# A change to a kernel

A Trainium2 kernel in raw Bass. Each change is traced through the code before it is run; then its result is given, and at the end why.

## The inputs

From the reference program:

~~~python
D_MODEL = 1024
BATCH = 1
SEQ = 256
DEPTH = 1
D_MIX = D_MODEL
D_POOL = D_MIX // 2
D_ATTN = D_MIX - D_POOL
POOL_WINDOWS = (2, 4, 8, 16)
N_POOL_GROUPS = len(POOL_WINDOWS)
POOL_GROUP_DIM = D_POOL // N_POOL_GROUPS
HEAD_DIM = 64
N_HEADS = D_ATTN // HEAD_DIM
DILATION_PAIRS = ((128, 1), (512, 4), (2048, 16))
Q_BLOCK = 128
D_PROJ_IN = D_POOL + 3 * D_ATTN
D_FF = 2816
N_MOD = 9
EPS = 1e-6
DEPTH_2 = 2
N_MIXERS = 2
N_HEADS_2 = D_MODEL // HEAD_DIM
MIX_WIDTH = N_HEADS_2 * HEAD_DIM
N_KV_A = max(1, N_HEADS_2 // 8)
N_KV_B = max(1, N_HEADS_2 // 4)
WINDOW = 128
MOBA_BLOCK = 256
MOBA_TOPK = 3
MOBA_Q_CHUNK = 16
ROPE_THETA = 10000.0
NORM_EPS = 1e-5
NEG = -1e30
N_LAYERS_A = (DEPTH_2 + 1) // 2
N_LAYERS_B = DEPTH_2 // 2
IN_A = 2 * MIX_WIDTH + 2 * N_KV_A * HEAD_DIM
IN_B = 2 * MIX_WIDTH + 2 * N_KV_B * HEAD_DIM
_drawn_inputs = setup_inputs
def setup_inputs(seed=0):
    out = dict(first_inputs(seed))
    for name, value in second_inputs(seed + 1).items():
        if name != "x":
            out[name + "_2"] = value
    return out
def setup_inputs(seed=0):
    import zlib
    import numpy as np
    out = dict(_drawn_inputs(seed))
    spreads = {}
    factors = {'b_ada': 2.69,
     'g_ffn1': 7.367,
     'g_mix': 4.872,
     'pool_scale': 5.284,
     'g_ffn2': 7.279,
     'norm_g_2': 8.0,
     'sinks_a_2': 5.317,
     'final_g_2': 2.943}
    for name, (base, spread) in spreads.items():
        noise = np.random.default_rng([zlib.crc32(name.encode()), seed]).standard_normal(out[name].shape)
        drawn = base * np.exp(spread * noise) if base else spread * noise
        out[name] = jnp.asarray(drawn.astype(out[name].dtype))
    for name, factor in factors.items():
        out[name] = (out[name] * factor).astype(out[name].dtype)
    return out
~~~

## The kernel

This version passes the check below. Parts that the changes do not touch are left out, as marked.

~~~python
from contextlib import ExitStack
import numpy as np
import concourse.bass as bass
from concourse import mybir
F32 = mybir.dt.float32
F32R = mybir.dt.float32r
ALU = mybir.AluOpType
ACT = mybir.ActivationFunctionType
AX_X = mybir.AxisListType.X
P = 128
S = 256
D = 1024
# ... lines 13 to 17 left out
NS = 3
# ... lines 19 to 48 left out
        w = 2 ** (g + 1)
        out[:, C_COUNT + 16 * g:C_COUNT + 16 * (g + 1)] = w / np.minimum(np.arange(16) + 1, w)
    return out
MIX_NORM = {"pool": 1, "window": 4, "causal": 5}
STAT = {4: 3, 5: 4}
def mixer_plan():
    u, p, r, h, g, y, z = 3 * FB, 0, 0, 0, 0, 0, 0
    mods = 20
    plans = {}
    for name in ("pool", "window", "causal"):
        steps = []
# ... lines 60 to 86 stand in the diff
                    y += 1
                else:
# ... lines 89 to 95 stand in the diff
                h += 4
            elif kind == "MOD":
                st["h"] = h
            elif kind == "TPV":
# ... lines 100 to 109 stand in the diff
            steps.append(st)
        for st, after in zip(steps, steps[1:]):
            st["next"] = after
        if name == "pool":
            u += 3 * FB
        plans[name] = steps
    assert u == 3 * FB + 12 + 3 * FB + 13 + 14
    return plans, u
PLANS, UNITS = mixer_plan()
BY_ROWS = range(19, 32)
ADA_SLOT = {a: 1 if 9 <= a < 19 else a % 2 for a in range(MOD_START, MOD_UNITS)}
ADA_SLOT.update({a: (0, 2, 1)[(a - 19) % 3] for a in BY_ROWS})
# ... lines 122 to 132 left out
RESIDUAL = {1: 0, 2: 1, 3: 2, 5: 3}
def build(nc, x, c, w_ada, b_ada, g_ffn1, w1_gate, w1_up, w1_down, g_mix, w_in, w_pool, pool_scale, w_out,
          g_ffn2, w2_gate, w2_up, w2_down, g_final, norm_g_2, w_in_a_2, sinks_a_2, w_in_b_2, w_out_2,
          final_g_2, shape_consts, out):
    with ExitStack() as ctx:
        def sb(name, shape, dt=F32):
            return ctx.enter_context(nc.sbuf_tensor(name, shape, dt))
        def sem(name):
            return ctx.enter_context(nc.semaphore(name))
        raw = sb("raw", [P, NS, UNIT])
        whi = sb("whi", [P, NS, UNIT], F32R)
        wlo = sb("wlo", [P, NS, UNIT], F32R)
# ... lines 145 to 158 left out
        kraw = sb("kraw", [P, 2, S])
        kd = sb("kd", [P, 4, S])
# ... lines 161 to 183 left out
        rcol = sb("rcol", [P, 2])
# ... lines 185 to 191 left out
        acc = [ctx.enter_context(nc.psum_tensor(f"acc{i}", [P, 512], F32)) for i in range(4)]
# ... lines 193 to 225 left out
        landed = [sem(f"landed{s}") for s in range(NS)]
        hi_done = sem("hi_done")
        lo_done = sem("lo_done")
# ... lines 229 to 259 left out
        plain_sums = sem("plain_sums")
        plain_mm = sem("plain_mm")
        plain_std = sem("plain_std")
        t_done = sem("t_done")
        nhi_done = sem("nhi_done")
        nlo_done = sem("nlo_done")
        silu_done = sem("silu_done")
        hid_done = sem("hid_done")
        hhi_done = sem("hhi_done")
        hlo_done = sem("hlo_done")
# ... lines 270 to 275 stand in the diff
        kd_done = sem("kd_done")
        pooled = sem("pooled")
        alibi_done = sem("alibi_done")
        sc_done = sem("sc_done")
        sm_read = sem("sm_read")
        nm_done = sem("nm_done")
        ex_done = sem("ex_done")
        p_done = sem("p_done")
        tp_done = sem("tp_done")
        pt_done = sem("pt_done")
# ... lines 286 to 308 left out
        in_w = {"pool": by_chunk(w_in[0]), "window": by_chunk(w_in_a_2[0]), "causal": by_chunk(w_in_b_2[0])}
        out_w = {"pool": by_chunk(w_out[0]), "window": by_chunk(w_out_2[0]), "causal": by_chunk(w_out_2[1])}
        first_col = {"pool": dict(U=0, Q=512, K=1024, V=1536), "window": dict(Q=0, KV=1024, Z=1280),
                     "causal": dict(Q=0, K=1024, V=1280, Z=1536)}
# ... lines 313 to 319 left out
        def head_place(mixer, local):
            kv = {"pool": local // 2, "window": local // 8, "causal": local // 4}[mixer]
            v = {"pool": local, "window": local // 8, "causal": local // 4}[mixer]
            return local % 2, kv, HD * v
        @block.sync
        def _(sp):
            def load_unit(u, view, add=0, reps=None):
                if u >= NS or reps is not None:
                    sp.wait_ge(lo_done, u - NS + 1 + (3 * reps if reps is not None else 0))
                sp.dma_start(raw[:, u % NS, :].rearrange("p (c n) -> p c n", c=view.shape[1]),
                             view).then_inc(landed[u % NS], 16)
# ... lines 331 to 353 left out
            for f in range(2):
# ... lines 355 to 361 left out
                first = f == 0
                if first:
# ... lines 364 to 370 left out
                for start, end in ((1, 4), (4, FB - 1)) if first else ((0, 4), (4, FB - 1)):
                    with sp.Fori(start, end) as j:
# ... lines 373 to 376 left out
                        if first:
                            load_ada(10, reps=j - 1)
                    if end == 4 and first:
                        sp.dma_start(consts[:, P:C_END], shape_consts[:, P:C_END]).then_inc(tables_in, 16)
                        load_ada(19)
                        load_ada(20)
                    elif end == 4:
                        load_ada(34)
                        load_ada(35)
                load_unit(base + 32, down[:, 2 * (FB - 1):2 * FB, :])
                if first:
                    sp.dma_start(wpool[:, :, :], w_pool[0].rearrange("g c d -> c g d")).then_inc(wpool_in, 16)
                    ada_after = {3 * FB: (21,), 3 * FB + 2: (22,), 3 * FB + 3: (23,), 3 * FB + 4: (24,), 3 * FB + 5: (25,),
                                 3 * FB + 6: (26,), 3 * FB + 7: (27,), 3 * FB + 8: (28,), 3 * FB + 9: (29,),
# ... lines 391 to 397 stand in the diff
                            load_unit(st["u"], out_w[name][:, :, n * UC:(n + 1) * UC])
                        else:
                            at = first_col[name][st["kind"]] + n * UC
                            load_unit(st["u"], in_w[name][:, :, at:at + UC])
                        for a in ada_after.get(st["u"], ()):
                            load_ada(a)
                if first:
                    sp.dma_start(fgain[:, :], final_g_2.rearrange("(a n) -> a n", a=1).to_broadcast([P, D])
                                 ).then_inc(late_in, 16)
                    sp.dma_start(sinks[:, :], sinks_a_2.to_broadcast([P, 16])).then_inc(late_in, 16)
# ... lines 408 to 413 left out
        def _(pool):
# ... lines 415 to 423 left out
            def add_squares(k):
                for m in range(1, 4):
# ... lines 426 to 428 left out
                    first = sq[:, 0] if m == 1 else std[:, :]
                    nc.gpsimd.tensor_tensor(std[:, :], first, sq[:, m], ALU.add).then_inc(sqs_done, 1)
# ... lines 431 to 466 left out
            for st in PLANS["pool"]:
                if st["kind"] == "U":
                    pool.wait_ge(job_out, st["p"] + 1)
                    pooling(2 * st["i"])
                    pooling(2 * st["i"] + 1)
                elif st["kind"] == "SC":
# ... lines 473 to 486 left out
        def _(act):
            def high(u, reps=None, by=None):
                if u >= UNITS:
                    return
                n = 16 * (u // NS + 1)
                act.wait_ge(landed[u % NS], n + 16 * reps if reps is not None else n)
                nc.scalar.activation(whi[:, u % NS], raw[:, u % NS], ACT.Copy).then_inc(hi_done, 1)
# ... lines 494 to 510 left out
            def input_high(k, chunks=range(DC)):
                for m in chunks:
                    act.wait_ge(res_done, DC * (3 if k == 4 else 5) + m + 1)
                    nc.scalar.activation(nhi[:, m], hT[:, m], ACT.Copy, scale=input_gain(k, m)).then_inc(nhi_done, 1)
# ... lines 515 to 526 left out
            def job(st):
                kind, i, mixer = st["kind"], st["i"], st["mixer"]
                if kind == "Z":
# ... lines 530 to 532 left out
                bank = acc[st["p"] % 2]
                pair = bank[:, :].rearrange("p (b n) -> p b n", b=2)
                if kind == "U":
                    ins = nc.scalar.activation(tmp[:, 2 * i:2 * i + 2, 8:8 + S], pair, ACT.Copy)
                elif kind == "K":
                    to = kd[:, 2 * i:2 * i + 2] if mixer == "pool" else kraw[:, :, :]
                    ins = nc.scalar.activation(to, pair, ACT.Copy)
                elif kind == "V" and mixer == "pool":
                    ins = nc.scalar.activation(vv[:, :, UC * i:UC * (i + 1)], pair, ACT.Copy)
                elif kind == "V":
                    act.wait_ge(rcol_done, 2)
                    for b in range(2):
# ... lines 545 to 551 stand in the diff
                    for b in range(2):
                        ins = nc.scalar.activation(vv[:, b, 0:P], bank[:, S + b * P:S + (b + 1) * P], ACT.Copy,
                                                   scale=rcol[:, b:b + 1])
                elif kind == "Q":
                    ins = nc.scalar.activation(qT[:, :, :] if mixer == "pool" else qraw[:, :, :], pair, ACT.Copy,
                                               scale=SCALE)
                elif kind == "Z":
                    if i:
                        act.wait_ge(og_done, z_pairs[mixer] + 2 * i)
                    ins = nc.scalar.activation(sz[:, :, :], pair, ACT.Tanh, scale=0.5)
                else:
                    if i:
                        act.wait_ge(ylo_done, st["y"])
                    for n in range(2):
                        ch = 48 + 2 * i + n
                        ins = nc.scalar.activation(kraw[:, n], pair[:, n], ACT.Copy, scale=gainT[:, ch:ch + 1])
                ins.then_inc(job_out, 1)
                if kind == "Z" or (kind == "Q" and st["next"]["kind"] == "TPV") or (kind == "V" and st["next"]["kind"] == "SC"):
                    return
                if kind == "W":
                    act.wait_ge(job_out, st["p"] + 1)
                    nc.scalar.activation(yhi[:, 2 * i:2 * i + 2], kraw[:, :, :], ACT.Copy).then_inc(yhi_done, 1)
                elif kind != "KV":
                    high(st["u"] + NS)
                if kind == "K" and mixer == "causal":
                    deviation(STAT[5])
                    load_exp()
            def duplicate(st):
                act.wait_ge(rope_done, st["r"] + 1)
                for half in range(2):
                    for src in range(2):
                        if st["mixer"] == "window":
                            to, of = kd[64 * half:64 * half + 64, src], kraw[64 * src:64 * src + 64, 0]
                        else:
                            to, of = kd[64 * half:64 * half + 64, src::2], kraw[64 * src:64 * src + 64, :]
                        ins = nc.scalar.activation(to, of, ACT.Copy)
                ins.then_inc(kd_done, 1)
                if st["mixer"] == "window":
                    act.wait_ge(plain_mm, 1)
                    nc.scalar.activation(std[:, :], ss_ps, ACT.Sqrt, bias=tiny[:, 0:1], scale=1.0 / D).then_inc(plain_std, 1)
                    load_exp()
            def softmax(st, heads=range(4)):
                for n in heads:
# ... lines 595 to 597 left out
                    if st["mixer"] == "window":
# ... lines 599 to 604 left out
            def probabilities(st, n):
                h = st["h"] + n
                act.wait_ge(tp_done, h + 1)
                nc.scalar.activation(probT[:, h % 2], tp[h % 2][:, 0:SW], ACT.Copy).then_inc(pt_done, 1)
            def outputs(st, early):
                if not early:
# ... lines 611 to 614 left out
                for n in range(2):
                    g = st["g"] + n
                    act.wait_ge(og_done, g + 1)
                    nc.scalar.activation(yhi[:, y_chunk(st, n)], og[:, g % 2], ACT.Copy).then_inc(yhi_done, 1)
            def mixer(name):
                before = None
                for st in PLANS[name]:
                    if st["kind"] == "Q" and st["next"]["kind"] == "TPV":
                        probabilities(st["next"], 0)
                        probabilities(st["next"], 1)
                        if before["kind"] == "SC" and name != "pool":
                            high(before["after"] + NS)
                    if st["kind"] == "Z" or st["kind"] == "V" and st["next"]["kind"] == "SC":
# ... lines 628 to 635 stand in the diff
                            job(before)
                            softmax(st, (2, 3))
                            st["after"] = before["u"]
                            if before["kind"] == "V" or st["next"]["kind"] != "Q":
                                high(before["u"] + NS)
                        else:
                            softmax(st)
                            high(st["late"] + NS)
                    elif st["kind"] == "TPV":
                        early = before["kind"] == "Q"
                        outputs(st, early)
                        if early and name == "pool":
                            st["next"]["late"] = before["u"]
                        elif early:
                            high(before["u"] + NS)
                    elif st["kind"] in ("OUTB", "OUT"):
                        j = st["i"]
                        if name == "causal":
                            act.wait_ge(fin_mm, j + 1)
                        else:
                            k = MIX_NORM[name] + 1
                            act.wait_ge(delta, DC * RESIDUAL[k] + 2 * j + 2)
# ... lines 658 to 663 left out
                        if j < 3 or name == "causal":
                            high(st["u"] + NS)
                    before = st
            def ffn(f):
# ... lines 668 to 675 left out
                def hidden_high(i, reps=None, buf=0):
                    act.wait_ge(hid_done, n0 + i + 1 + (reps if reps is not None else 0))
                    nc.scalar.activation(hid_hi[buf][:, :, :], hidden, ACT.Copy).then_inc(hhi_done, 1)
# ... lines 679 to 741 left out
            mixer("window")
            high(PLANS["causal"][0]["u"] + 2)
            mixer("causal")
# ... lines 745 to 755 left out
        def _(dve):
# ... lines 757 to 761 left out
            def low(u, reps=None):
                if u >= UNITS:
                    return
                dve.wait_ge(hi_done, u + 1 + (3 * reps if reps is not None else 0))
                nc.vector.tensor_tensor(wlo[:, u % NS], raw[:, u % NS], whi[:, u % NS].bitcast(F32),
                                        ALU.subtract).then_inc(lo_done, 1)
            def residual(k, chunks=range(DC)):
                for m in chunks:
                    dve.wait_ge(delta, DC * RESIDUAL[k] + 2 * (m // 2) + 2)
                    bank = acc[m // 2] if k in (1, 3) else out_acc[RESIDUAL[k]][m // 2]
                    upd = bank[:, (m % 2) * S:(m % 2 + 1) * S]
# ... lines 773 to 811 left out
            def token_column(k):
                dve.wait_ge(rcol_sum, k - 3)
                nc.vector.tensor_copy(rcol[:, :], rcol_ps).then_inc(rcol_done, 1)
            def plain_inverse():
                dve.wait_ge(plain_std, 1)
                link(nc.vector.reciprocal(rstd3, std[:, :]))
            def first_output(chunks):
                for m in chunks:
                    nc.vector.scalar_tensor_tensor(out=hT[:, m], in0=hT[:, m], scalar=gainT[:, gain_col[3] + m:gain_col[3] + m + 1],
                                                   in1=rstd3, op0=ALU.mult, op1=ALU.mult).then_inc(res_done, 1)
# ... lines 822 to 863 left out
                    nc.vector.scalar_tensor_tensor(out=tn[:, m % 4], in0=hT[:, m], scalar=norm_gain(0, m),
                                                   in1=rstd[:, :], op0=ALU.mult, op1=ALU.mult).then_inc(t_done, 1)
                for m in (2 * i, 2 * i + 1):
                    dve.wait_ge(nhi_done, m + 1)
                    nc.vector.scalar_tensor_tensor(out=nlo[:, m], in0=tn[:, m % 4], scalar=norm_shift(0, m),
                                                   in1=nhi[:, m].bitcast(F32), op0=ALU.add,
                                                   op1=ALU.subtract).then_inc(nlo_done, 1)
            def job(st):
                if st["kind"] == "W":
                    dve.wait_ge(yhi_done, st["y"] + 1)
# ... lines 874 to 886 stand in the diff
                    src, ps = kraw[:, 0], rot_ps[:, 0:S]
                    a, b, to, co, si = rope_c[:, 0], rope_s[:, 0], kraw[:, 0], cos_r, sin_r
                else:
                    src = kraw[:, :, :] if st["kind"] == "ROTK" else qraw[:, :, :]
                    ps = rot_ps[:, :].rearrange("p (b n) -> p b n", b=2)
                    a, b, co, si = rope_c, rope_s, cos2, sin2
                    to = kraw[:, :, :] if st["kind"] == "ROTK" else qT[:, :, :]
                nc.vector.tensor_tensor(a, src, co, ALU.mult).then_inc(dve_step, 1)
                dve.wait_ge(rot_done, st["r"] + 1)
                steps[0] += 1
                link(nc.vector.tensor_tensor(b, ps, si, ALU.mult))
                nc.vector.tensor_tensor(to, a, b, ALU.add).then_inc(rope_done, 1)
            def masked_max(st, n):
# ... lines 900 to 905 left out
                else:
                    at = C_WIN if st["mixer"] == "window" else C_CAUSAL
# ... lines 908 to 914 left out
                if st["mixer"] == "window":
# ... lines 916 to 920 left out
            def divide(st, n):
# ... lines 922 to 924 left out
                if st["mixer"] == "window":
# ... lines 926 to 940 left out
                        ins = nc.vector.scalar_tensor_tensor(out=og[:, g % 2], in0=o, scalar=0.5, in1=sz[:, n],
                                                             op0=ALU.mult, op1=ALU.mult)
                    ins.then_inc(og_done, 1)
                    ch = y_chunk(st, n)
                    dve.wait_ge(yhi_done, st["y"] + n + 1)
                    nc.vector.tensor_tensor(ylo[:, ch], og[:, g % 2], yhi[:, ch].bitcast(F32),
                                            ALU.subtract).then_inc(ylo_done, 1)
            def mixer(name):
                before, query = None, None
                for st in PLANS[name]:
# ... lines 951 to 969 stand in the diff
                                scale_z(before)
                            divide(st, 1)
                            masked_max(st, 2)
                            if before["kind"] == "Z":
                                gate(before)
                        else:
                            divide(st, 0)
                            masked_max(st, 2)
                            divide(st, 1)
# ... lines 979 to 991 stand in the diff
                            residual(MIX_NORM[name] + 1, range(2 * st["i"], 2 * st["i"] + 2))
                        if name == "window":
                            input_low(5, 2 * st["i"])
                            input_low(5, 2 * st["i"] + 1)
                        if st["i"] < 3 or name == "causal":
                            low(st["u"] + NS)
                    elif kind == "ROW":
                        copy_late_row(st["i"])
                    elif kind == "MOD":
                        mod_out(st["i"], mod2_ps if st["i"] == 30 else mod3_ps)
                    before = st
# ... lines 1003 to 1006 left out
            def gate(st):
                dve.wait_ge(job_out, st["p"] + 1)
                pair = acc[st["p"] % 2][:, :].rearrange("p (b n) -> p b n", b=2)
                nc.vector.scalar_tensor_tensor(out=sz[:, :, :], in0=sz[:, :, :], scalar=1.0, in1=pair, op0=ALU.add,
                                               op1=ALU.mult).then_inc(z_done, 1)
            def ffn(f):
# ... lines 1013 to 1025 left out
                low(base + 3)
                dve.wait_ge(ffn_used, done + 2)
                hidden_product(0)
                low(base + 4)
# ... lines 1030 to 1033 left out
                for start, end in ((0, FB - 2),) if f == 0 else ((0, 2), (2, 6), (6, FB - 2)):
                    with dve.Fori(start, end) as j:
                        u = base + 2
                        low(u + 3, reps=j)
                        dve.wait_ge(ffn_used, 3 * j + (done + 4))
                        hidden_product(1, reps=j)
                        low(u + 4, reps=j)
                        hidden_low(1, reps=j)
                        low(u + 5, reps=j)
# ... lines 1043 to 1052 left out
                low(u + 3)
# ... lines 1054 to 1056 left out
                low(u + 4)
                if f == 0:
                    low(u + 5)
# ... lines 1060 to 1069 left out
                else:
# ... lines 1071 to 1075 left out
                    low(u + 5)
# ... lines 1077 to 1094 left out
            for i in range(4):
                if i:
                    copy_row(2 * i)
                if i == 3:
                    low(0)
# ... lines 1100 to 1102 left out
            low(1)
            low(2)
            ffn(0)
            normalise(1)
            low(FFN_UNIT[0] + 3 * FB + 2)
# ... lines 1108 to 1112 left out
            low(FFN_UNIT[1] + 2)
            ffn(1)
            low(FFN_UNIT[1] + 3 * FB + 2)
            dve.wait_ge(late_in, 32)
            dve.wait_ge(cols_done, 1)
            mixer("window")
            low(PLANS["causal"][0]["u"] + 2)
            mixer("causal")
# ... lines 1121 to 1131 left out
        def _(pe):
            mm = nc.tensor.matmul
            def split_product(to, stat_hi, stat_lo, mov_hi, mov_lo, first, last):
                mm(to, stat_hi, mov_hi, start=first, stop=False, skip_group_check=True)
                mm(to, stat_hi, mov_lo, start=False, stop=False, skip_group_check=True)
                return mm(to, stat_lo, mov_hi, start=False, stop=last, skip_group_check=True)
            def sum_squares(k, m, first, last=False):
# ... lines 1139 to 1143 left out
                mm(ss_ps, ones[:, :], src, start=first, stop=last).then_inc(ss_done, 1)
# ... lines 1145 to 1184 left out
            def project(bank, slot, k=None, chunks=(0, 1), over=range(DC)):
                hi, lo = rows8(whi, slot), rows8(wlo, slot)
                order = [(m, ch) for m in chunks for ch in range(DC)]
                if k is not None:
                    order = [(m, ch) for ch in over for m in chunks]
                for m, ch in order:
# ... lines 1191 to 1193 left out
                    ins = split_product(bank[:, m * S:(m + 1) * S], hi[:, ch, at], lo[:, ch, at],
                                        nhi[:, ch], nlo[:, ch], ch == 0 and (k is None or m == 0), ch == DC - 1)
                return ins
            def project_rows(bank, slot, col, width, at0):
                hi, lo = rows8(whi, slot), rows8(wlo, slot)
                for b in range(2):
                    for ch in range(DC):
                        tok = slice(b * P, (b + 1) * P)
                        to = bank[:, at0 + b * width:at0 + (b + 1) * width]
                        w = slice(col, col + width)
                        mm(to, nhi[:, ch, tok], hi[:, ch, w], start=(ch == 0), stop=False, skip_group_check=True)
                        mm(to, nhi[:, ch, tok], lo[:, ch, w], start=False, stop=False, skip_group_check=True)
                        ins = mm(to, nlo[:, ch, tok], hi[:, ch, w], start=False, stop=(ch == DC - 1),
                                 skip_group_check=True)
                return ins
            def job(st):
                kind, p = st["kind"], st["p"]
                if p >= 2:
                    pe.wait_ge(job_out, p - 1)
# ... lines 1213 to 1223 stand in the diff
                    pe.wait_ge(wpool_in, 16)
                    for n in range(2):
                        g = 2 * st["i"] + n
                        ins = mm(bank[:, n * S:(n + 1) * S], wpool[:, g], tmp[:, g, 8:8 + S], start=True, stop=True)
                    ins.then_inc(job_done, 1)
                    return
                u = st["u"]
                pe.wait_ge(lo_done, u + 1)
                k = MIX_NORM[st["mixer"]] if st["first"] else None
# ... lines 1233 to 1243 stand in the diff
                elif kind == "Q" and st["next"]["kind"] == "TPV":
                    project(bank, u % NS, chunks=(0,))
                    if st["mixer"] == "pool":
                        pe.wait_ge(macc_done, 28)
                        pe.wait_ge(mod_done, 26)
                    transposes(st["next"], 0)
                    transposes(st["next"], 1)
                    ins = project(bank, u % NS, chunks=(1,))
                elif kind == "Z":
                    if st["mixer"] == "window" and st["i"] == 0:
# ... lines 1254 to 1256 left out
                    project(bank, u % NS, chunks=(0,))
                    scores(st["next"], (0, 1))
                    ins = project(bank, u % NS, chunks=(1,))
                else:
                    ins = project(bank, u % NS, k)
                ins.then_inc(job_done, 1)
                if st["first"] and st["mixer"] != "pool":
                    for n, m in enumerate((None, 4, 5, 6, 7)):
                        sum_squares(STAT[k], m, n == 0, n == 4)
            def token_columns(k):
                pe.wait_ge(rstd_done, k - 3)
                for b in range(2):
# ... lines 1269 to 1275 stand in the diff
                    pe.wait_ge(sm_read, st["h_before"])
                if st["kind"] == "ROTK" and st["mixer"] == "window":
                    mm(rot_ps[:, 0:S], rotation, kraw[:, 0], start=True, stop=True).then_inc(rot_done, 1)
                else:
                    src = kraw if st["kind"] == "ROTK" else qraw
                    mm(rot_ps[:, :], rotation, src[:, :, :].rearrange("p b n -> p (b n)"), start=True,
                       stop=True).then_inc(rot_done, 1)
            def scores(st, heads):
                if st["mixer"] == "pool":
                    pe.wait_ge(job_out, st["q"] + 1)
                    pe.wait_ge(mod_done, st["mods"])
                else:
                    pe.wait_ge(rope_done, st["rots"])
                    pe.wait_ge(kd_done, 1 if st["mixer"] == "window" else 2)
# ... lines 1290 to 1306 left out
            def values(st, pair):
# ... lines 1308 to 1311 left out
                if st["mixer"] == "window" and st["local"] == 0:
# ... lines 1313 to 1322 left out
            def attend(st, early):
                if not early:
# ... lines 1325 to 1329 left out
                if st["next"]["kind"] == "ROTQ":
                    rotate(st["next"])
# ... lines 1332 to 1335 left out
            def out_product(st, j, m, chunks, first, last):
                hi, lo = rows8(whi, st["u"] % NS), rows8(wlo, st["u"] % NS)
                at = slice(m * P, (m + 1) * P)
                for ch in chunks:
                    if j == 0 and m == 0:
                        y_ready(st, ch)
                    to = out_acc[RESIDUAL[MIX_NORM[st["mixer"]] + 1]][j]
                    ins = split_product(to[:, m * S:(m + 1) * S], hi[:, ch, at], lo[:, ch, at], yhi[:, ch],
                                        ylo[:, ch], first and ch == chunks[0], last and ch == chunks[-1])
                return ins
            def out_rows(st, j, b, chunks, last):
                hi, lo = rows8(whi, st["u"] % NS), rows8(wlo, st["u"] % NS)
                tok = slice(b * P, (b + 1) * P)
                to = out_acc["last"][j][:, b * S:(b + 1) * S]
                for ch in chunks:
                    if j == 0 and b == 0:
                        y_ready(st, ch)
                    mm(to, yhi[:, ch, tok], hi[:, ch], start=False, stop=False, skip_group_check=True)
                    mm(to, yhi[:, ch, tok], lo[:, ch], start=False, stop=False, skip_group_check=True)
                    ins = mm(to, ylo[:, ch, tok], hi[:, ch], start=False, stop=last and ch == chunks[-1],
                             skip_group_check=True)
                return ins
            def residual_rows(j):
                for b in range(2):
                    for n in range(2):
                        at = b * S + n * P
                        mm(out_acc["last"][j][:, at:at + P], hT[:, 2 * j + n, b * P:(b + 1) * P], ident,
                           start=(b == 0 and n == 0), stop=False, skip_group_check=True)
            def out_step(st, before):
                kind, last_layer = st["kind"], st["mixer"] == "causal"
                j = st["i"]
                k = MIX_NORM[st["mixer"]] + 1
                early, late = range(0, 6), range(6, 8)
# ... lines 1369 to 1391 stand in the diff
                    return
                if kind == "OUTA":
                    out_product(st, 0, 0, early, True, False)
                    if st["mixer"] == "pool":
# ... lines 1396 to 1404 stand in the diff
                    for m in range(2):
                        out_product(st, j, m, range(DC), True, True).then_inc(delta, 1)
                        if k == 2:
                            sums_within(k, 2 * j + m)
            def mixer(name):
                before = None
                for st in PLANS[name]:
                    kind = st["kind"]
                    if st.get("job"):
                        job(st)
                    elif kind in ("ROTK", "ROTQ"):
                        if before["kind"] != "TPV":
                            rotate(st)
                    elif kind == "SC":
                        if st["next"]["kind"] == "OUTA" and name == "pool":
                            scores(st, (0, 1))
                        else:
# ... lines 1422 to 1428 stand in the diff
                    elif kind == "MOD":
                        ps = mod3_ps
                        if st["i"] == 30:
                            sums_after(2)
                            pe.wait_ge(sm_read, st["h"])
                            ps = mod2_ps
                        pe.wait_ge(mod_done, st["i"])
                        mod_sum(st["i"], ps[:, 0:2])
                        mod_sum(st["i"] + 1, ps[:, 2:4])
                    before = st
            def ffn(f):
                base, n0, k = FFN_UNIT[f], FB * f, FFN_NORM[f]
                def gate(u, i, reps=None, norm=None):
                    add = reps if reps is not None else 0
                    pe.wait_ge(lo_done, u + 1 + 3 * add)
                    if n0 + i > 0:
                        pe.wait_ge(silu_done, n0 + i + add)
                    if norm == 0:
                        project(sc[0], u % NS, norm, over=range(0, 2))
                        pair_sums(3)
                    project(sc[0], u % NS, norm, over=range(2 if norm == 0 else 0, DC)).then_inc(ffn_used, 1)
                def up(u, i, reps=None):
                    add = reps if reps is not None else 0
                    pe.wait_ge(lo_done, u + 1 + 3 * add)
                    if n0 + i > 0:
                        pe.wait_ge(hid_done, n0 + i + add)
                    project(sc[1], u % NS).then_inc(ffn_used, 1)
                def down(u, i, reps=None, buf=0):
                    add = reps if reps is not None else 0
                    hi, lo = rows2(whi, u % NS), rows2(wlo, u % NS)
                    first = reps is None and i == 0
                    pe.wait_ge(lo_done, u + 1 + 3 * add)
                    pe.wait_ge(hlo_done, n0 + i + 1 + add)
                    for m in range(DC):
                        for n in range(2):
                            at = slice(m * P, (m + 1) * P)
                            ins = split_product(acc[m // 2][:, (m % 2) * S:(m % 2 + 1) * S], hi[:, n, at], lo[:, n, at],
                                                hid_hi[buf][:, n], hid_lo[buf][:, n],
                                                first and m % 2 == 0 and n == 0, False)
# ... lines 1468 to 1484 left out
                for m, ins in down(base + 32, FB - 1, buf=1):
                    ins.then_inc(delta, 1)
# ... lines 1487 to 1521 left out
            mixer("window")
            mixer("causal")
tnum = {0: 0, 1: 1, 2: 2, 4: 3, 5: 4}
z_pairs = {"window": 4, "causal": 12}
def y_chunk(st, n):
    return st["local"] // 2 + n + (4 if st["mixer"] == "pool" else 0)
def heads_before_rotations():
    done = 0
    for name in ("pool", "window", "causal"):
        for st in PLANS[name]:
            if st["kind"] == "TPV":
                done = st["h"] + 4
            elif st["kind"] in ("ROTK", "ROTQ"):
# ... lines 1535 to 1554 left out
~~~

## The check

Each version is built for the chip and then run in the instruction-level simulator with its race detector on. The run must end, and the outputs must be finite and agree with the reference within bounds. A version can fail by a data race, a semaphore race, a deadlock, NaN or inf, wrong values, a read of memory that it has not written, or a refusal by the build. The simulator fills memory that was never written with NaN and refuses most reads of bytes that still belong to an earlier tile. The race detector takes semaphore waits and drains, with what follows from them, as order. Queue order serves between TensorE's matmuls and transposes, except in the row-tile case below; on another engine it does not order a compute instruction's write after an earlier compute instruction's read, whatever the distance. It also counts as data races, when nothing orders them, two engines on one PSUM bank and 32-partition quadrant, reads included; two matmuls from different row tiles of one tiling mode into one bank and quadrant; and two Pool instructions in which different Q7 cores both read or both write the same 16 partitions, the cores being counted from each operand's start partition. A wait on an engine's compute instruction covers its earlier compute instructions. Most reads of SBUF or PSUM bytes last written under another tensor's name are refused, padding included.

## Change 1, to the kernel above

~~~diff
--- before.py
+++ after.py
@@ -60,27 +60,27 @@
         first_job, first_head, first_pair, first_y, first_rot = p, h, g, y, r
         if name == "pool":
             order = ["U0", "ROW20", "U1", "ROW21", "K0", "MOD20", "ROW22", "K1", "ROW23", "V0", "MOD22", "ROW24",
-                     "Q0", "ROW25", "W0", "MOD24", "ROW26", "W1", "ROW27", "V1", "SC0", "Q1", "TPV0", "SC1", "OUTA",
+                     "Q0", "ROW25", "W0", "MOD24", "ROW26", "W1", "ROW27", "V1", "SC0", "Q1", "TPV0", "SC1", "OUTA", "OUTC",
                      "TPV1", "OUTB", "MOD26", "ROW28", "OUT1", "ROW29", "OUT2", "MOD28", "ROW30", "OUT3", "ROW31",
                      "MOD30"]
         else:
-            order = ["KV0", "Q0"] if name == "window" else ["K0", "V0", "Q0"]
-            order += ["ROTK", "ROTQ", "Z0", "SC0"]
+            order = ["KV0", "ROTK", "Q0"] if name == "window" else ["K0", "Q0", "ROTK", "V0"]
+            order += ["ROTQ", "Z0", "SC0"]
             for i in range(1, 4):
                 order += [f"Q{i}", f"TPV{i - 1}", "ROTQ", f"Z{i}", f"SC{i}"]
-            order += ["OUTA", "TPV3", "OUTB", "OUT1", "OUT2", "OUT3"]
+            order += ["OUTA", "OUTC", "TPV3", "OUTB", "OUT1", "OUT2", "OUT3"]
         for what in order:
             kind, i = what.rstrip("0123456789"), what.lstrip("ABCDEFGHIJKLMNOPQRSTUVWXYZ")
             i = int(i) if i else 0
             st = dict(kind=kind, i=i, mixer=name)
             if kind in ("U", "K", "V", "KV", "Q", "Z", "W"):
-                st.update(job=True, p=p, first=p == first_job)
+                st.update(job=True, p=p, first=p == first_job, second=p == first_job + 1)
                 if kind == "Q":
                     q = p
                 p += 1
                 st["zs"] = z if kind == "Z" and i else 0
                 st["z"] = z
-                st["rcol"] = name != "pool" and kind == "Q" and i == 0
+                st["rcol"] = kind == {"pool": "", "window": "Q", "causal": "V"}[name] and i == 0
                 z += kind == "Z"
                 if kind == "W":
                     st["y"] = y
@@ -89,7 +89,7 @@
                     st["u"] = u
                     u += 1
             elif kind in ("ROTK", "ROTQ"):
-                st.update(r=r, p=p - 1 if kind == "ROTQ" else first_job)
+                st.update(r=r, p=q if kind == "ROTQ" else first_job)
                 r += 1
             elif kind == "SC":
                 st.update(h=h, local=h - first_head, rots=r, mods=mods, q=q)
@@ -100,10 +100,10 @@
                 st.update(h=first_head + 4 * i, g=g, y=y, local=4 * i)
                 g += 2
                 y += 2
-            elif kind in ("OUTA", "OUTB", "OUT"):
-                st["u"] = u
+            elif kind in ("OUTA", "OUTB", "OUTC", "OUT"):
+                st["u"] = u + (kind == "OUTC")
                 st["first_y"] = first_y
-                if kind != "OUTA":
+                if kind in ("OUTB", "OUT"):
                     u += 1
             st["jobs"] = p
             st["zs_all"] = z
@@ -270,6 +270,7 @@
         delta = sem("delta")
         job_done = sem("job_done")
         job_out = sem("job_out")
+        k_out = sem("k_out")
         z_done = sem("z_done")
         rot_done = sem("rot_done")
         rope_done = sem("rope_done")
@@ -391,7 +392,7 @@
                                  3 * FB + 10: (30,), 3 * FB + 11: (31,)}
                 for name in ("pool",) if first else ("window", "causal"):
                     for st in PLANS[name]:
-                        if "u" not in st or st["kind"] == "OUTA":
+                        if "u" not in st or st["kind"] in ("OUTA", "OUTC"):
                             continue
                         n = st["i"] if st["kind"] != "OUTB" else 0
                         if st["kind"] in ("OUTB", "OUT"):
@@ -545,7 +546,7 @@
                         ins = nc.scalar.activation(vv[:, b, UC * i:UC * (i + 1)], pair[:, b], ACT.Copy,
                                                    scale=rcol[:, b:b + 1])
                 elif kind == "KV":
-                    nc.scalar.activation(kraw[:, 0], bank[:, 0:S], ACT.Copy)
+                    nc.scalar.activation(kraw[:, 0], bank[:, 0:S], ACT.Copy).then_inc(k_out, 1)
                     deviation(STAT[4])
                     high(st["u"] + NS)
                     act.wait_ge(rcol_done, 1)
@@ -628,8 +629,10 @@
                         pass
                     elif st.get("job"):
                         job(st)
-                    elif st["kind"] == "ROTK":
+                    elif st["kind"] == "ROTK" and name == "causal":
                         duplicate(st)
+                    elif st["kind"] == "ROTQ" and name == "window" and before["kind"] == "Q":
+                        duplicate(PLANS[name][1])
                     elif st["kind"] == "SC":
                         if before["kind"] in ("Z", "V"):
                             softmax(st, (0, 1))
@@ -874,13 +877,16 @@
                     i = st["i"]
                     nc.vector.tensor_tensor(ylo[:, 2 * i:2 * i + 2], kraw[:, :, :], yhi[:, 2 * i:2 * i + 2].bitcast(F32),
                                             ALU.subtract).then_inc(ylo_done, 1)
-                elif st["kind"] == "Q" and st["next"]["kind"] in ("TPV", "ROTK") or st["next"]["kind"] == "SC":
+                elif st["kind"] == "Q" and st["next"]["kind"] in ("TPV", "ROTK", "ROTQ") or st["next"]["kind"] == "SC":
                     pass
                 else:
                     low(st["u"] + NS)
             def rope(st):
                 one = st["mixer"] == "window" and st["kind"] == "ROTK"
-                dve.wait_ge(job_out, st["p"] + 1)
+                if one:
+                    dve.wait_ge(k_out, 1)
+                else:
+                    dve.wait_ge(job_out, st["p"] + 1)
                 if st["r"]:
                     dve.wait_ge(rope_done, st["r"])
                 if one:
@@ -951,19 +957,28 @@
                     kind = st["kind"]
                     if kind == "Q":
                         query = st
-                    if kind == "V" and name == "causal" or kind == "Q" and name == "window" and st["rcol"]:
+                    if st.get("rcol"):
                         token_column(MIX_NORM[name])
+                        if name == "window":
+                            low(st["u"] - 1 + NS)
                     if st.get("first") and name != "pool":
                         token_scales(MIX_NORM[name])
-                    if st.get("job"):
+                    if kind == "KV" or kind == "V" and name == "causal":
+                        pass
+                    elif st.get("job"):
                         job(st)
-                    elif kind in ("ROTK", "ROTQ"):
+                    elif kind == "ROTK":
                         rope(st)
-                        if kind == "ROTQ":
-                            low(query["u"] + NS)
+                    elif kind == "ROTQ" and query["i"] == 0:
+                        rope(st)
+                        low(query["u"] + NS)
+                        if name == "causal":
+                            low(query["u"] + 1 + NS)
                     elif kind == "SC":
                         masked_max(st, 0)
                         masked_max(st, 1)
+                        if before["kind"] == "Z" and before["i"]:
+                            low(query["u"] + NS)
                         if before["kind"] in ("Z", "V"):
                             divide(st, 0)
                             if before["kind"] == "Z":
@@ -979,13 +994,14 @@
                         masked_max(st, 3)
                         divide(st, 2)
                         divide(st, 3)
+                        if name == "window" and before["i"] == 0:
+                            plain_inverse()
+                        elif name == "window" and before["i"] < 3:
+                            first_output(range(4 * before["i"] - 4, 4 * before["i"]))
                         low((before if before["kind"] in ("Z", "V") else query)["u"] + NS)
-                        if name == "window":
-                            if before["i"] == 0:
-                                plain_inverse()
-                            elif before["i"] < 3:
-                                first_output(range(4 * before["i"] - 4, 4 * before["i"]))
                     elif kind == "TPV":
+                        if st["next"]["kind"] == "ROTQ":
+                            rope(st["next"])
                         outputs(st)
                     elif kind in ("OUTB", "OUT"):
                         if name != "causal":
@@ -1213,11 +1229,11 @@
                 if st["zs"]:
                     pe.wait_ge(z_done, st["zs"])
                 bank = acc[p % 2]
-                if st["mixer"] == "window" and (st["first"] or st["rcol"]):
+                if st["mixer"] == "window" and (st["first"] or st["second"]):
                     pe.wait_ge(res_done, DC * 3 + 2 * (p % 2) + 2)
                 elif st["mixer"] == "causal" and st["first"]:
                     pe.wait_ge(res_done, DC * 5 + 6)
-                elif st["mixer"] == "causal" and kind == "V":
+                elif st["mixer"] == "causal" and st["second"]:
                     pe.wait_ge(res_done, DC * 5 + 8)
                 if kind == "W":
                     pe.wait_ge(pooled, 2 * st["i"] + 2)
@@ -1233,11 +1249,13 @@
                 if kind == "V" and st["next"]["kind"] == "SC":
                     scores(st["next"], (0, 1))
                 if kind == "V":
+                    if st["rcol"]:
+                        token_columns(MIX_NORM[st["mixer"]])
                     ins = project_rows(bank, u % NS, 0, UC, 0)
                 elif kind == "KV":
                     project(bank, u % NS, k, chunks=(0,))
                     ins = project_rows(bank, u % NS, P, P, S)
-                elif st.get("rcol"):
+                elif st["rcol"]:
                     project(bank, u % NS, chunks=(0,))
                     token_columns(MIX_NORM[st["mixer"]])
                     ins = project(bank, u % NS, chunks=(1,))
@@ -1269,7 +1287,10 @@
                     ins = mm(rcol_ps[:, b:b + 1], rstd[:, b * P:(b + 1) * P], ident[:, 0:1], start=True, stop=True)
                 ins.then_inc(rcol_sum, 1)
             def rotate(st):
-                pe.wait_ge(job_out, st["p"] + 1)
+                if st["mixer"] == "window" and st["kind"] == "ROTK":
+                    pe.wait_ge(k_out, 1)
+                else:
+                    pe.wait_ge(job_out, st["p"] + 1)
                 if st["r"]:
                     pe.wait_ge(rope_done, st["r"])
                 if st["h_before"]:
@@ -1369,23 +1390,27 @@
                 if kind in ("OUTA", "OUT"):
                     pe.wait_ge(lo_done, st["u"] + 1)
                     pe.wait_ge(job_out, st["jobs"] - (kind == "OUTA"))
-                    if kind == "OUT" and st["zs_all"]:
+                elif kind == "OUTC":
+                    pe.wait_ge(lo_done, st["u"] + 1)
+                    pe.wait_ge(job_out, st["jobs"])
+                    if st["zs_all"]:
                         pe.wait_ge(z_done, st["zs_all"])
                 if last_layer:
                     if kind == "OUTA":
                         residual_rows(0)
                         out_rows(st, 0, 0, early, False)
                         out_rows(st, 0, 1, early, False)
-                        pe.wait_ge(job_out, st["jobs"])
-                        pe.wait_ge(z_done, st["zs_all"])
+                        return
+                    if kind == "OUTC":
                         residual_rows(1)
+                        out_rows(st, 1, 0, early, False)
+                        out_rows(st, 1, 1, early, False)
                         return
-                    if kind == "OUTB":
-                        out_rows(st, 0, 0, late, True)
-                        ins = out_rows(st, 0, 1, late, True)
+                    if kind == "OUTB" or j == 1:
+                        out_rows(st, j, 0, late, True)
+                        ins = out_rows(st, j, 1, late, True)
                     else:
-                        if j >= 2:
-                            residual_rows(j)
+                        residual_rows(j)
                         out_rows(st, j, 0, range(DC), True)
                         ins = out_rows(st, j, 1, range(DC), True)
                     ins.then_inc(fin_mm, 1)
@@ -1396,9 +1421,13 @@
                         scores(before, (2, 3))
                     out_product(st, 0, 1, early, False, False)
                     return
-                if kind == "OUTB":
-                    out_product(st, 0, 0, late, False, True).then_inc(delta, 1)
-                    out_product(st, 0, 1, late, False, True).then_inc(delta, 1)
+                if kind == "OUTC":
+                    out_product(st, 1, 0, early, True, False)
+                    out_product(st, 1, 1, early, False, False)
+                    return
+                if kind == "OUTB" or j == 1:
+                    out_product(st, j, 0, late, False, True).then_inc(delta, 1)
+                    out_product(st, j, 1, late, False, True).then_inc(delta, 1)
                 else:
                     if j >= 2:
                         pe.wait_ge(res_done, DC * k + 2 * (j - 1))
@@ -1422,7 +1451,7 @@
                             scores(st, (2, 3) if before["kind"] in ("Z", "V") else range(4))
                     elif kind == "TPV":
                         attend(st, before["kind"] == "Q")
-                    elif kind in ("OUTA", "OUTB", "OUT"):
+                    elif kind in ("OUTA", "OUTB", "OUTC", "OUT"):
                         out_step(st, before)
                     elif kind == "ROW":
                         late_rows(st["i"])
~~~

### Trace

1. Hunks, in order.
   - Plan: OUTC follows OUTA in all three mixers. Window starts KV0, ROTK, Q0, ROTQ, Z0. Causal starts K0, Q0, ROTK, V0, ROTQ, Z0. The new key is `second`, and `rcol` is redefined; ROTQ takes `p=q`; OUTC takes unit `u + 1`.
   - Semaphore `k_out` is added, and the loader skips OUTC.
   - ACT: the KV copy into `kraw[:, 0]` raises `k_out`; window `duplicate` moves to the first ROTQ.
   - DVE: `token_column`, `low` and `rope` move. Ropes for i>0 run ahead of `outputs`. `plain_inverse` and `first_output` precede a `low`.
   - PE: `second` waits, `token_columns` before causal V0, `rotate` on `k_out`, and OUT1 split into OUTC (chunks 0..5) and a late part (6..7).

2. Units. Pool: U0, U1, K0, K1, V0, Q0, V1, Q1 is 8, plus 4 output units, 12. Window: 9+4=13. Causal: 10+4=14. OUTC does not advance `u`, because only `kind in ("OUTB", "OUT")` does. The assertion holds, and OUTC at `u + 1` names OUT1's unit.

3. Do the `low` calls keep unit order? In window, with KV at u0, lows up to u0+2 precede the new ones.
   - Q0 gives `low(st["u"] - 1 + NS)` = u0+3, ROTQ gives u0+4, the end of SC0 gives u0+5.
   - SC1 gives u0+6 after two maxima and u0+7 at its end. SC3 gives u0+10 and u0+11.
   
   In causal, with K0 at c0, K0 gives c0+3, ROTQ gives c0+4 and c0+5, SC0 gives c0+6, and SC3 gives c0+11 and c0+12. Each unit appears once and in order. ACT's highs follow the same order: K0 c0+3, Q0 c0+4, V0 c0+5.

4. Can the window start deadlock? PE runs KV, its sums, then `rotate` on `k_out` 1, which ACT raises before `deviation`. DVE runs `token_scales`, then `rope`, which needs only `k_out` and that rotation. PE then runs Q0 half 0 and `token_columns`; DVE copies rcol; ACT finishes KV. Q0 needs `job_out >= p - 1`, which excludes KV. No cycle appears.

5. Window `duplicate(PLANS[name][1])` names ROTK. It fires where `before["kind"] == "Q"`, which is only the first ROTQ, since later ones follow TPV. Its `kd_done` increment comes before its wait on `plain_mm`, so Z0's scores on PE are not held by that wait. `kraw` is read only after `rope_done` 1. Closed.

6. Causal start. Q0 is now the second job and waits `DC * 5 + 8`, as V0 did. ROTK's rotation and rope precede V0 on PE and DVE. V0 then raises `rcol_sum` 2, DVE raises `rcol_done` 2, and ACT reads the column. `duplicate` waits for ROTK's rope, which no longer depends on V0. ACT therefore reaches V0.

7. Could `rcol_ps` share the rotation bank? The old causal order put `rotate(ROTK)`, waiting only on K0's `job_out` and old ropes, after `token_columns`, with nothing holding it behind DVE's rcol copy. A shared bank would have raced in the passing code, and `rot_ps` is used across 512 columns. The banks differ.

8. Does `rope` still see finished cos and sin tables? Formerly the window rope was covered through `rcol_done` and KV's `job_out`; now `k_out` covers only ACT's copy. DVE queue order gives no read-after-write safety: the Trainium skill's Vector page reports stale reads without a semaphore. In old causal, the only wait near this was `rcol_sum` 2, reaching back to `rstd_done`. The end of `token_scales` is left out. A table write not closed by `link` would race here, and the printed lines do not show one.

9. Ropes moved ahead of `outputs`. PE issues `rotate(st["next"])` inside `attend`, and ACT completes Q_i before its own `outputs`. `qT` is rewritten after DVE has met the four maxima of the preceding SC, so PE's score reads are finished. PE may still run values while DVE reads `rot_ps`. The `sm_read` wait ties that bank to scores; the placement of the value bank is unprinted.

10. OUTC banks. Pool's last job is p=9, window's is p=18, causal's is p=28. OUTC waits `job_out >= st["jobs"]` and, where needed, `z_done >= st["zs_all"]`, the same release OUT1 used. At j=2 the wait for two residual chunks, and at j=3 for four, fits a two-bank rotation. Causal already opened j=1 through `residual_rows(1)` before TPV3.

11. OUTC flags. The first matmul of m=0 starts the bank; m=1 uses start False, so its cleared columns overwrite first and then add. The late part uses `first` False for both. The PSUM page's `first_mm` rule clears bits once per bank, and here only one start occurs. In causal, `residual_rows(1)` holds that start.

12. Is OUTC's weight ready? Pool SC0 ends with `low(V1.u + 3)`, unit +9, which is OUT1. Window SC3 gives u0+10 after `masked_max(st, 1)`, whose scores were issued in Z3. The last gate needs head 2's scores, which PE issues before OUTA. OUTC therefore cannot block its own release. `y_ready` for chunks 0..5 was met in OUTA on the same queue.

13. Lost call. The old pool OUT1 ran `if k == 2: sums_within(k, 2 * j + m)` with indices 2 and 3; the new `kind == "OUTB" or j == 1` branch does not. If the helper sums a chunk at those indices, a partial sum and its `ss_done` are lost, and ACT waits for ever. If it lags by four chunks, matching the `res_done` waits at j=2 and j=3, it does nothing there. Its body is left out, so neither reading is fixed.

14. `plain_inverse` and `first_output` keep their order between themselves. `plain_std` is raised by ACT inside `duplicate`, before softmax. The skipped `low` wait concerned weight slots. `first_output` rewrites `hT` after input reads ordered by many later jobs.

15. Weighing. Every printed order, unit, bank release and start flag closes. Some dependencies rest on unseen lines: `sums_within` at indices 2 and 3 (a deadlock if active), the end of `token_scales` (a race if unlinked) and the placement of the value bank in step 9. The riskiest new access is OUTC's write to the last job's bank, closed by `pe.wait_ge(job_out, st["jobs"])` with `z_done`. A pass is forecast, with the lost `sums_within` call as the main doubt.

Verdict before the run: it passes the check (chance of passing: 62 in 100).

### Result

The version passed the check.

## Why change 1 passed

A near version failed with a data race:

~~~text
RaceCondition: Single-core race (core 0)
WRITE(kd) without proper synchronization with prior op READ(kd) which is PE instruction #4360, but this WRITE is only synchronized with PE instructions through #4335.
Prior Instruction I-5008 :  PE Matmult wait:S[sm_read]>=11 out=[dt.float32@sc0_set:[[512, 128], [1, 128]]] in=[dt.float32@kd_set:[[1024, 64], [1, 128]], dt.float32@qT_set:[[512, 64], [1, 128]]] start_tensor_calc=True stop_tensor_calc=True tile_size=(64, 128) tile_position=(0, 0) 
Current Instruction I-985 : ACT Activation wait:S[rope_done]>=1 out=[dt.float32@kd_set:[[1024, 64], [1, 256]]] in=[dt.float32@kraw_set:[[512, 64], [1, 256]], 0, 1, 0] func=ActivationFunctionType.Copy 
~~~

From that version to this one:

~~~diff
--- before.py
+++ after.py
@@ -632,5 +632,5 @@
                     elif st["kind"] == "ROTK" and name == "causal":
                         duplicate(st)
-                    elif st["kind"] == "ROTQ" and name == "window" and before["i"] == 0:
+                    elif st["kind"] == "ROTQ" and name == "window" and before["kind"] == "Q":
                         duplicate(PLANS[name][1])
                     elif st["kind"] == "SC":
~~~

The place most easily broken is the relocated ACT call `duplicate(PLANS[name][1])`, which rewrites `kd` from `kraw`. The window plan holds four ROTQ steps: the first follows Q0, the others follow TPV0, TPV1 and TPV2. `before["kind"] == "Q"` picks only the first.

The near version tested `before["i"] == 0`. That holds after Q0 and again after TPV0, whose `i` is also 0, so `kd` was copied a second time at the ROTQ after TPV0. The second copy's wait, `act.wait_ge(rope_done, st["r"] + 1)`, uses ROTK's old value and orders nothing new.

The message fits: ACT writes `kd` from `kraw` with `wait:S[rope_done]>=1`, unordered with a PE read into `sc0`. That read waits for `sm_read` 11. Pool uses heads 0..7 and window SC0 uses 8..11, so the reader is likely head 12, the first of SC1, issued inside Z1. The bodies that would confirm this are left out.

The deciding rule comes from the message: a write needs synchronisation with the earlier read on the other engine. The architecture page likewise calls unsynced concurrent access to the same memory a real hazard. In the passing version the only window copy precedes its own `kd_done` increment, and window scores wait for `kd_done`.

On a chip. No chip run of this version is shown, and a pass in the simulator leaves that open.

The trace in hindsight. The forecast was right. Step 5 decided it, naming the `before["kind"] == "Q"` test and why the later ROTQ steps miss it. It did not mention that TPV0 also carries `i` 0.

Step 7 is false in "waiting only on K0's `job_out` and old ropes": `rotate` also has `pe.wait_ge(sm_read, st["h_before"])`. That wait concerns earlier heads, so the inference about the bank stands.

Step 8 is false in "the only wait near this was `rcol_sum` 2". In the old causal order DVE also ran V0's `low(st["u"] + NS)` before the rope. Its `hi_done` wait needs the `high` that ACT issues after `act.wait_ge(rcol_done, 2)`, and `rcol_done` 2 follows `token_scales` on DVE. The old causal rope was therefore covered, and the new one, which runs before V0, loses that cover, so the doubt of step 8 applied to both mixers.

The recounted units (12, 13, 14), low orders and last jobs (9, 18, 28) hold. Steps 8, 9 and 13 rested on left-out bodies. The pass settles for the check that no table race, value-bank race or lost-sum deadlock arises; the passing version has none that the check detects.

To carry over. When a call moves under a test on the previous step of a plan, list every step that meets the test: an index such as `i` is shared by several kinds. A repeated copy keeps its old semaphore threshold and does not wait for newer readers.
